# A change to a kernel

A Trainium2 kernel in Tile. Each change is traced through the code before it is run; then its result is given, and at the end why.

## The inputs

From the reference program:

~~~python
D_MODEL = 1024
BATCH = 1
SEQ = 2048
DEPTH = 1
CHUNK = 64
Q_BLOCK = 128
ROPE_THETA = 500000.0
ROPE_FRACTION = 4
LN_EPS = 1e-5
A_HEADS = 8
A_HEAD_DIM = 64
A_WIDTH = A_HEADS * A_HEAD_DIM
IDX_HEADS = 8
IDX_DIM = 32
TOPK_MAX = 256
B_HEADS = 4
B_HEAD_DIM = 64
B_WIDTH = B_HEADS * 2 * B_HEAD_DIM
MEM_LEN = 256
C_HEADS = 4
C_HEAD_DIM = 128
C_WIDTH = C_HEADS * C_HEAD_DIM
N_BRANCH = 3
DEEPNORM_ALPHA = (2.0 * DEPTH) ** 0.25
DEEPNORM_BETA = (8.0 * DEPTH) ** -0.25
IN_SPLITS = (
    A_HEADS * A_HEAD_DIM,
    A_HEAD_DIM,
    A_HEAD_DIM,
    A_WIDTH,
    IDX_HEADS * IDX_DIM,
    IDX_DIM,
    IDX_HEADS,
    B_WIDTH,
    B_WIDTH,
    B_WIDTH,
    B_WIDTH,
    C_WIDTH,
    C_WIDTH,
    N_BRANCH * D_MODEL,
)
VALUE_SPLITS = (2, 9)
IN_WIDTH = sum(IN_SPLITS)
kernel_name = 'hybrid_dsa_diffattn_memxattn_deepnorm'
_drawn_inputs = setup_inputs
def setup_inputs(seed: int = 0) -> dict:
    key = jax.random.key(seed)
    ks = jax.random.split(key, 16)
    f32 = jnp.float32
    x = jax.random.normal(ks[0], (BATCH, SEQ, D_MODEL), f32)
    mem = jax.random.normal(ks[1], (BATCH, MEM_LEN, D_MODEL), f32)
    ln_in_g = 1.0 + 0.02 * jax.random.normal(ks[2], (D_MODEL,), f32)
    ln_in_b = 0.02 * jax.random.normal(ks[3], (D_MODEL,), f32)
    col_scale = jnp.concatenate([jnp.full((s,), DEEPNORM_BETA if i in VALUE_SPLITS else 1.0, f32)
                                 for i, s in enumerate(IN_SPLITS)])
    w_in = jax.random.normal(ks[4], (DEPTH, D_MODEL, IN_WIDTH), f32) * (D_MODEL ** -0.5) * col_scale
    kv_scale = jnp.concatenate([jnp.ones((C_WIDTH,), f32), jnp.full((C_WIDTH,), DEEPNORM_BETA, f32)])
    w_mem_kv = jax.random.normal(ks[5], (DEPTH, D_MODEL, 2 * C_WIDTH), f32) * (D_MODEL ** -0.5) * kv_scale
    diff_lambda = 0.1 * jax.random.normal(ks[6], (DEPTH, 4, B_HEAD_DIM), f32)
    diff_norm_g = 1.0 + 0.02 * jax.random.normal(ks[7], (DEPTH, 2 * B_HEAD_DIM), f32)
    w_proj_a = jax.random.normal(ks[8], (DEPTH, A_WIDTH, D_MODEL), f32) * (A_WIDTH ** -0.5) * DEEPNORM_BETA
    w_proj_b = jax.random.normal(ks[9], (DEPTH, B_WIDTH, D_MODEL), f32) * (B_WIDTH ** -0.5) * DEEPNORM_BETA
    w_proj_c = jax.random.normal(ks[10], (DEPTH, C_WIDTH, D_MODEL), f32) * (C_WIDTH ** -0.5) * DEEPNORM_BETA
    w_out = jax.random.normal(ks[11], (DEPTH, D_MODEL, D_MODEL), f32) * (D_MODEL ** -0.5) * DEEPNORM_BETA
    ln_g = 1.0 + 0.02 * jax.random.normal(ks[12], (DEPTH, D_MODEL), f32)
    ln_b = 0.02 * jax.random.normal(ks[13], (DEPTH, D_MODEL), f32)
    return {'x': x, 'mem': mem, 'ln_in_g': ln_in_g, 'ln_in_b': ln_in_b, 'w_in': w_in,
            'w_mem_kv': w_mem_kv, 'diff_lambda': diff_lambda, 'diff_norm_g': diff_norm_g,
            'w_proj_a': w_proj_a, 'w_proj_b': w_proj_b, 'w_proj_c': w_proj_c, 'w_out': w_out,
            'ln_g': ln_g, 'ln_b': ln_b}
def setup_inputs(seed=0):
    import zlib
    import numpy as np
    out = dict(_drawn_inputs(seed))
    spreads = {}
    factors = {'mem': 8.0,
     'ln_in_g': 2.759,
     'w_mem_kv': 8.0,
     'diff_lambda': 15.645,
     'diff_norm_g': 64.0,
     'w_proj_a': 8.0,
     'w_proj_c': 8.0,
     'ln_g': 8.346,
     'ln_b': 7.941}
    for name, (base, spread) in spreads.items():
        noise = np.random.default_rng([zlib.crc32(name.encode()), seed]).standard_normal(out[name].shape)
        drawn = base * np.exp(spread * noise) if base else spread * noise
        out[name] = __import__('jax').numpy.asarray(drawn.astype(out[name].dtype))
    for name, factor in factors.items():
        out[name] = (out[name] * factor).astype(out[name].dtype)
    return out
~~~

## The kernel

This version passes the check below. Parts that the changes do not touch are left out, as marked.

~~~python
import math
from contextlib import ExitStack
import concourse.bass as bass
import concourse.tile as tile
from concourse import mybir
from concourse._compat import with_exitstack
from concourse.masks import make_identity
F32 = mybir.dt.float32
F32R = mybir.dt.float32r
BF16 = mybir.dt.bfloat16
F16 = mybir.dt.float16
I32 = mybir.dt.int32
# ... lines 13 to 15 left out
PSUM = bass.MemoryType.PSUM
DRAM = bass.MemoryType.DRAM
S = 2048
D = 1024
NB = S // 128
NP = NB // 2
NQ = NB // 4
KT = D // 128
# ... lines 24 to 26 left out
LAM_INIT = 0.8 - 0.6 * math.exp(0.0)
NEG = -1e30
LOW = -3e38
LAM_MAX = 1e24
PB = 4
EC = 1024
GV = 3
AHEAD = 1
EARLY = 4
WO = (1, 1)
# ... lines 37 to 42 stand in the diff
C_IQ, C_IK, C_IW = 1152, 1408, 1440
C_BQ, C_BK, C_BV, C_BG = 1448, 1960, 2472, 2984
C_CQ, C_CG, C_MG = 3496, 4008, 4520
IN_W = 7592
W_AI = 424
@with_exitstack
def tile_layer(ctx, tc, x, mem, ln_in_g, ln_in_b, w_in, w_mem_kv, diff_lambda, diff_norm_g,
               w_proj_a, w_proj_b, w_proj_c, w_out, ln_g, ln_b, rope, out):
    nc = tc.nc
    V, A, G, PE, SP = nc.vector, nc.scalar, nc.gpsimd, nc.tensor, nc.sync
    def rows(ap1d, n):
        return bass.AP(tensor=ap1d.tensor, offset=ap1d.offset, ap=[[0, 128], [1, n]])
    def split(H, L, src, eh, el):
        if eh is G:
            G.tensor_scalar(H, src, 1.0, 1.0, op0=ALU.mult, op1=ALU.mult)
        elif eh is A:
            A.copy(H, src)
        else:
            V.tensor_copy(H, src)
        el.tensor_tensor(L, src, H.bitcast(F32), op=ALU.subtract)
    def mm3(ps, lH, lL, rH, rL, start, stop):
        PE.matmul(ps, lH, rH, start=start, stop=False)
        PE.matmul(ps, lH, rL, start=False, stop=False)
        PE.matmul(ps, lL, rH, start=False, stop=stop)
# ... lines 67 to 69 left out
    ht_d = [dram(f"ht_d{b}", [128, KT, 128]) for b in range(8)]
    h_d = [dram(f"h_d{b}", [128, D]) for b in range(NB)]
    qa_d = [[dram(f"qa_d{j}_{p}", [2, 256, 256]) for p in range(NP)] for j in range(2)]
    qi_d = [[dram(f"qi_d{j}_{p}", [2, 128, 256]) for p in range(NP)] for j in range(2)]
    ka_d = dram("ka_d", [128, S])
    va_d = dram("va_d", [128, NB, 128])
    ki_d = dram("ki_d", [128, S])
    iw_d = dram("iw_d", [128, NB, 8])
    bias_d = [dram(f"bias_d{b}", [128, (b + 1) * 128], BF16) for b in range(NB)]
    qb_d = [[dram(f"qb_d{j}_{p}", [2, 256, 256]) for p in range(NP)] for j in range(2)]
    kb_d = [[dram(f"kb_d{j}_{q}", [2, 256, 512]) for q in range(NQ)] for j in range(2)]
    vb_d = [[dram(f"vb_d{j}_{p}", [2, 128, 2, 256]) for p in range(NP)] for j in range(2)]
# ... lines 82 to 84 left out
    sg_d = [[dram(f"sg_d{r}_{q}", [128, 4, 512]) for q in range(NQ)] for r in range(3)]
    tm_d = [[dram(f"tm_d{r}_{q}", [128, KT, 512]) for q in range(NQ)] for r in range(3)]
    oa_d = [dram(f"oa_d{b}", [128, 512]) for b in range(NB)]
    ob_d = [dram(f"ob_d{b}", [128, 512]) for b in range(NB)]
    mg_d = [dram(f"mg_d{p}", [128, KT, 256]) for p in range(NP)]
    const = ctx.enter_context(tc.tile_pool(name="const", bufs=1))
    idf = const.tile([128, 128], F32, name="idf")
    make_identity(nc, idf)
    idr = const.tile([128, 128], F32R, name="idr")
    V.tensor_copy(idr, idf)
    diag = const.tile([128, 128], F32, name="diag")
    V.memset(diag, 0.0)
    V.memset(diag[0:64, 64:128], NEG)
    mhalf = const.tile([128, 1], F32, name="mhalf")
    V.memset(mhalf, -0.5)
    def rstd_of(pool, dst, var, mul):
        G.tensor_scalar(dst, var, mul, EPS, op0=ALU.mult, op1=ALU.add)
        G.tensor_tensor(dst, dst, mhalf, op=ALU.pow)
    def norm_stats(pool, src, n=2):
        st = pool.tile([128, 4, 6], F32, name="st")[:, :n]
        for i in range(n):
            V.bn_stats(st[:, i], src[:, D // n * i:D // n * (i + 1)])
        mv = pool.tile([128, 2], F32, name="mv")
        V.bn_aggr(mv, st)
        rs = pool.tile([128, 1], F32, name="rs")
        rstd_of(pool, rs, mv[:, 1:2], 1.0)
        return mv[:, 0:1], rs
    def rope_apply(pool, view, nh, half, c0, p):
        w = 2 * half
        r = rp[:, 2 * p:2 * p + 2]
        ct = r[:, :, None, c0:c0 + w].to_broadcast([128, 2, nh, w])
        sn = r[:, :, None, c0 + w:c0 + w + half].to_broadcast([128, 2, nh, half])
        sp = r[:, :, None, c0 + w + half:c0 + 2 * w].to_broadcast([128, 2, nh, half])
        t = pool.tile([128, 2, nh, w], F32, name="rt", tag="rt", bufs=2)
        last_rope[0] = G.tensor_tensor(t[:, :, :, :half], view[:, :, :, half:w], sn, op=ALU.mult).ins
        G.tensor_tensor(t[:, :, :, half:w], view[:, :, :, :half], sp, op=ALU.mult)
        G.tensor_tensor(view[:, :, :, :w], view[:, :, :, :w], ct, op=ALU.mult)
        G.tensor_tensor(view[:, :, :, :w], view[:, :, :, :w], t, op=ALU.add)
    def w_view(w, r0, nk, c0, n):
        return bass.AP(tensor=w.tensor, offset=w.offset + r0 * w.shape[-1] + c0,
                       ap=[[w.shape[-1], 128], [128 * w.shape[-1], nk], [1, n]])
    def pool(name, bufs, space=None, side="left"):
        kw = {} if space is None else {"space": space}
        return tc.alloc_tile_pool(name=name, bufs=bufs, side=side, reuse_waits="tile", **kw)
    hTp = pool("hTp", 1)
    H4 = hTp.tile([128, 2, 2, KT, 512], F32R, name="H4")
# ... lines 131 to 133 left out
    def hT_of(b):
        return H4[:, b // 4 % 2, :, :, 128 * (b % 4):128 * (b % 4 + 1)]
# ... lines 136 to 138 left out
    dqs = pool("dqs", 2, PSUM)
# ... lines 140 to 143 left out
    rp = dp.tile([128, NB, 48], F32, name="rp", bufs=1)
# ... lines 145 to 151 left out
    def part_hT(h, xt, i, bank, t0):
        psp, tag, nb = bank
        ps = psp.tile([128, 4, 128], F32, name="psT", tag=tag, bufs=nb)
        for c in range(4):
            PE.transpose(ps[:, c], xt[:, c * 128:(c + 1) * 128], idf)
# ... lines 157 to 160 left out
    def prologue(b, banks):
        xt = xin[b]
        mu, rs = norm_stats(p1, xt)
        if b < 8:
            nb = p1.tile([128, 1], F32, name="nb")
            G.tensor_scalar(nb, mu, rs, -1.0, op0=ALU.mult, op1=ALU.mult)
            A.activation(xt, xt, AF.Identity, bias=nb, scale=rs)
        else:
            V.tensor_scalar(xt, xt, mu, rs, op0=ALU.subtract, op1=ALU.mult)
        (V if b < GV else G).tensor_tensor(xt, xt, gin, op=ALU.mult)
        V.tensor_tensor(xt, xt, bin_, op=ALU.add)
        SP.dma_start(h_d[b], xt)
        to_hT(hT_of(b), xt, banks)
    def save_hT(b):
        xt = p1.tile([128, KT, 128], F32, name="xt")
        h = hT_of(b).bitcast(F32)
        G.tensor_tensor(xt, h[:, 0], h[:, 1], op=ALU.add)
        SP.dma_start(ht_d[b], xt)
    def reload(b):
        xt = p1.tile([128, KT, 128], F32, name="xt")
        SP.dma_start(xt, ht_d[b])
        h = hT_of(b)
        split(h[:, 0], h[:, 1], xt, A, V)
    def heads_out(o, groups, stores):
# ... lines 185 to 189 left out
        else:
            pt = dqs.tile([128, n, 2, 128], F32, name="dpt", bufs=1)
        for u, (c0, cn) in enumerate(groups):
            for i in range(2):
                PE.transpose(pt[:cn, u, i], o[:, i, c0:c0 + cn], idf)
        for u0, u1 in ((0, 2),) if groups[-1][1] == 128 else ((0, n - 1), (n - 1, n)):
            cn = groups[u0][1]
            with tc.high_priority():
                split(e[:cn, 0, u0:u1], e[:cn, 1, u0:u1], pt[:cn, u0:u1], A, V)
        ef = e.bitcast(F32)
        for dst, src in stores(ef):
            SP.dma_start(dst, src)
    def load_win(cols, eh=G, el=G, rpool=None):
        w = dw.tile([128, 2, KT, 256], F32R, name="w")
        n = sum(c for _, c in cols)
        for i in range(2):
            if rpool is None:
                raw = dw.tile([128, 4, 256], F32, name="wr", bufs=1)
            else:
                raw = rpool.tile([128, 4, 256], F32, name="wr")
            o0 = 0
            for c0, cn in cols:
                SP.dma_start(raw[:, :, o0:o0 + cn], w_view(w_in, i * 512, 4, c0, cn))
                o0 += cn
            split(w[:, 0, 4 * i:4 * i + 4, :n], w[:, 1, 4 * i:4 * i + 4, :n], raw[:, :, :n], eh, el)
        return w
    def dense(kind, half, cols, idx, w=None):
# ... lines 217 to 232 stand in the diff
                h = hT_of(2 * p + i)
                for k in range(KT):
# ... lines 235 to 240 stand in the diff
            if half == 0 and i:
                w = xw.tile([128, 2, 4, W_AI], F32R, name="w1", bufs=1)
            else:
                w = dw.tile([128, 2, KT, 256], F32R, name="w")
                w = w.rearrange("p a k c -> p (a k c)")[:, :8 * W_AI].rearrange("p (a k c) -> p a k c", a=2, k=4)
            W.append(w)
            for c0, cols in ((0, [(C_AK, 128), (C_IQ, 128)]), (256, [(C_IQ + 128, W_AI - 256)])):
                n = sum(c for _, c in cols)
                raw = dw.tile([128, 4, 256], F32, name="wr", bufs=1)
# ... lines 250 to 253 left out
                split(w[:, 0, :, c0:c0 + n], w[:, 1, :, c0:c0 + n], raw[:, :, :n], A if half == 0 else G, G)
        for p in range(4 * half, 4 * half + 4):
            ps = [dqs.tile([128, 512], F32, name="dps") for _ in range(2)]
            for a in range(2):
                for i in range(2):
                    h = hT_of(2 * p + i)
                    for k in range(4):
                        kk = 4 * a + k
                        mm3(ps[i][:, :W_AI], h[:, 0, kk], h[:, 1, kk], W[a][:, 0, k], W[a][:, 1, k], kk == 0, kk == KT - 1)
            with tc.high_priority():
                o = [dw.tile([128, 2, 256], F32, name="do", bufs=3) for _ in range(2)]
                with tc.high_priority():
# ... lines 266 to 270 left out
    def emit_gate(kind, idx, g, q, ps):
        if kind == "cq":
            for a in range(2):
                o = dw.tile([128, 512], F32R, name="do", bufs=3)
                if a == 0:
                    A.copy(o, ps)
                    H = o
                else:
                    V.tensor_tensor(o, ps, H.bitcast(F32), op=ALU.subtract)
                SP.dma_start(cq_d[q][:, 2 * idx + g, a], o.bitcast(F32))
            return
        r, j = idx
        o = dw.tile([128, 512], F32, name="do", bufs=3)
        A.activation(o, ps, AF.Tanh, scale=0.5)
        if kind == "sg":
            V.scalar_tensor_tensor(o, o, 1.0, ps, op0=ALU.add, op1=ALU.mult)
        SP.dma_start((sg_d if kind == "sg" else tm_d)[r][q][:, 2 * j + g], o)
    def emit(kind, idx, p, ps, n, o=None):
        if kind != "bv" and o is None:
            o = dw.tile([128, 2, 256], F32, name="do", bufs=3)
        if kind == "bv":
            v = dp.tile([128, 2, 2, 2, 128], F32R, name="de", bufs=4)
            with tc.high_priority():
# ... lines 294 to 296 left out
            SP.dma_start(vb_d[idx][p].rearrange("h p i e -> p h (i e)"),
                         v.bitcast(F32).rearrange("p h i a d -> p h (i a d)"))
            return
        if ps is not None:
            with tc.high_priority():
                A.copy(o[:, :, :n], ps[:, :, :n])
        tok = slice(256 * p, 256 * p + 256)
        if kind in ("aq", "bq", "bk"):
            v = o.rearrange("p i (h d) -> p i h d", d=64)
            rope_apply(dp, v, 4, 8, 0, p)
            if kind == "bk":
                dst = kb_d[idx][p // 2][:, :, 256 * (p % 2):256 * (p % 2) + 256]
            else:
                dst = {"aq": qa_d, "bq": qb_d}[kind][idx][p]
            heads_out(o, [(0, 128), (128, 128)],
                      lambda e: [(dst.rearrange("a (u p) t -> p (a u) t", u=2), e.rearrange("p a u i t -> p (a u) (i t)"))])
        elif kind == "ai0":
# ... lines 314 to 324 left out
        else:
# ... lines 326 to 331 left out
            iwt = dp.tile([128, 2, 8], F32, name="iwt")
            V.tensor_scalar(iwt, o[:, :, 160:168], 1.0 / 16.0, None, op0=ALU.mult)
            SP.dma_start(iw_d[:, 2 * p:2 * p + 2], iwt)
    def dense_ai(half):
        for j in range(2):
            dense("aq", half, [(C_AQ + 256 * j, 256)], j, W0 if half == 0 and j == 0 else None)
        early[0] = False
        dense_ai01(half)
    def dense_b(half):
# ... lines 341 to 355 stand in the diff
        for t in range(2):
            for i in range(2):
                xt = dw.tile([128, 512], F32, name="do", bufs=3)
                SP.dma_start(xt, mem[t * 128:(t + 1) * 128, 512 * i:512 * (i + 1)])
                part_hT(hm[0], xt, i, (dqs, "dpt", 1), 128 * t)
    def dense_mem(j):
        w = dw.tile([128, 2, KT, 256], F32R, name="w")
        for i in range(2):
            raw = dw.tile([128, 4, 256], F32, name="wr", bufs=1)
            SP.dma_start(raw, w_view(w_mem_kv, i * 512, 4, 256 * j, 256))
            split(w[:, 0, 4 * i:4 * i + 4], w[:, 1, 4 * i:4 * i + 4], raw, G, G)
        ps = dqs.tile([128, 2, 256], F32, name="dps")
        for i in range(2):
            c = slice(i * 128, (i + 1) * 128)
            if j < 2:
                for k in range(KT):
                    mm3(ps[:, i], w[:, 0, k, c], w[:, 1, k, c], hm[0][:, 0, k], hm[0][:, 1, k], k == 0, k == KT - 1)
            else:
                for k in range(KT):
                    mm3(ps[:, i], hm[0][:, 0, k, c], hm[0][:, 1, k, c], w[:, 0, k], w[:, 1, k], k == 0, k == KT - 1)
        for i in range(2):
            o = dw.tile([128, 2, 256], F32R, name="do", bufs=3)
            if j < 2:
                split(o[:, 0], o[:, 1], ps[:, i], A, V)
                SP.dma_start(mk_d[:, 2 * j + i], o.bitcast(F32))
            else:
                h0 = 2 * (j - 2)
                ov = o.rearrange("p a (h d) -> p (a h d)", d=128).rearrange("p (h a d) -> p h a d", h=2, a=2)
                pv = ps[:, i].rearrange("p (h d) -> p h d", d=128)
                split(ov[:, :, 0], ov[:, :, 1], pv, A, V)
                SP.dma_start(mv_d[:, i, h0:h0 + 2].rearrange("p h a d -> p (h a d)"),
                             o.bitcast(F32).rearrange("p a c -> p (a c)"))
    for b in range(1, 8):
        load_x(b, xp)
        if b == 1:
            SP.dma_start(gin, rows(ln_in_g, D))
            SP.dma_start(bin_, rows(ln_in_b, D))
            W0 = load_win([(C_AQ, 256)], A, G, xw)
# ... lines 394 to 404 left out
    def load_ki(half):
        for p in range(4 * half, 4 * half + 4):
# ... lines 407 to 412 left out
    def topk_group(blocks):
# ... lines 414 to 417 left out
        for b in sorted(blocks, reverse=True):
            L = (b + 1) * 128
            cost = {0: (L * 1.04 + 130), 1: L * 0.833 + 280}
# ... lines 421 to 423 left out
        sall = tk.tile([128, sum(b + 1 for b in blocks) * 128], F32, name="sall")
        off = 0
        for b in blocks:
            L = (b + 1) * 128
            s = sc[b] = sall[:, off:off + L]
            off += L
            QI = []
            for j in range(2):
                qi = tk.tile([128, 4, 128], F32R, name="qi", bufs=3)
                src = qi_d[j][b // 2][:, :, (b % 2) * 128:(b % 2 + 1) * 128].rearrange("a (h d) t -> a d h t", h=4)
                for r in range(4):
                    SP.dma_start(qi.bitcast(F32)[32 * r:32 * r + 32], src[r // 2])
# ... lines 436 to 439 left out
            for h in range(8):
                for c0 in range(0, L, 512):
                    cn = min(512, L - c0)
                    ps = tq.tile([128, 512], F32, name="ips")
                    for e0 in range(0, cn, 256):
                        en = min(256, cn - e0)
                        PE.matmul(ps[:, e0:e0 + en], QI[h // 4][:, h % 4], KI[(c0 + e0) // 256][:, :en], start=True, stop=True)
# ... lines 447 to 450 left out
                    A.activation(r[:, :cn], ps[:, :cn], AF.Relu)
                    if h == 0:
                        V.tensor_scalar(s[:, c0:c0 + cn], r[:, :cn], iw[:, h:h + 1], None, op0=ALU.mult)
                    else:
                        V.scalar_tensor_tensor(s[:, c0:c0 + cn], r[:, :cn], iw[:, h:h + 1], s[:, c0:c0 + cn],
                                               op0=ALU.mult, op1=ALU.add)
            V.memset(s[0:64, L - 64:L], LOW)
# ... lines 458 to 462 left out
        for i, b in enumerate(blocks):
# ... lines 464 to 468 left out
        ja = tk.tile([128, S], BF16, name="ja", tag="ir", bufs=3)
        jd = tk.tile([128, S], BF16, name="jd", tag="ir", bufs=3)
        pf = tk.tile([128, S], F16, name="pf", tag="ir", bufs=3)
# ... lines 472 to 475 left out
        def count(i, b, t, op, dst):
            L = (b + 1) * 128
            V.tensor_scalar(jd[:, :L], sc[b], t.bitcast(F32)[:, i:i + 1], None, op0=op, op1=ALU.add,
                            accum_out=dst[:, i:i + 1])
        V.memset(thr, 0)
        for p in range(31, -1, -1):
# ... lines 482 to 486 left out
            for i, b in enumerate(blocks):
                L = (b + 1) * 128
                if on_act[b]:
                    A.activation(ja[:, :L], sc[b], AF.Sign, bias=thr.bitcast(F32)[:, i:i + 1], scale=-1.0,
# ... lines 491 to 493 left out
            V.tensor_tensor(bit, cnt, lim, op=ALU.is_le)
# ... lines 495 to 498 left out
        V.tensor_scalar(low, pre, 0xFFFF, None, op0=ALU.bitwise_and)
        V.tensor_scalar(low, low, 1, None, op0=ALU.add)
        V.tensor_scalar(car, low, 16, None, op0=ALU.logical_shift_right)
        V.tensor_scalar(low, low, 0xFFFF, None, op0=ALU.bitwise_and)
        V.tensor_scalar(cand, pre, 16, 0xFFFF, op0=ALU.logical_shift_right, op1=ALU.bitwise_and)
        V.tensor_tensor(cand, cand, car, op=ALU.add)
        V.tensor_scalar(cand, cand, 16, None, op0=ALU.logical_shift_left)
        V.tensor_tensor(cand, cand, low, op=ALU.bitwise_or)
        to_float(thr, cand)
        V.memset(cnt, 0.0)
        for i, b in enumerate(blocks):
# ... lines 510 to 512 left out
        V.tensor_tensor(bit, cnt, lim, op=ALU.is_ge)
# ... lines 514 to 517 left out
        for i, b in enumerate(blocks):
            L = (b + 1) * 128
            t = tf.bitcast(F32)[:, i:i + 1]
            e, g, m = ja[:, :L], jd[:, :L], pf.bitcast(BF16)[:, :L]
            G.tensor_scalar(e, sc[b], t, None, op0=ALU.is_equal)
            count(i, b, tf, ALU.is_gt, cnt)
            V.tensor_scalar(need[:, i:i + 1], cnt[:, i:i + 1], -1.0, float(TOPK), op0=ALU.mult, op1=ALU.add)
            V.tensor_tensor_scan(pf[:, :L], ones.to_broadcast([128, L]), e, 0.0, op0=ALU.mult, op1=ALU.add)
            V.scalar_tensor_tensor(e, pf[:, :L], need[:, i:i + 1], e, op0=ALU.is_le, op1=ALU.mult)
            V.tensor_tensor(e, e, g, op=ALU.add)
            V.tensor_scalar(m, e, -NEG, NEG, op0=ALU.mult, op1=ALU.add)
            SP.dma_start(bias_d[b], m)
    load_ki(0)
    topk_group(list(range(2, 8)))
    with tc.issue_after(rope0):
        for b in range(8):
            save_hT(b)
    dense_b(0)
    for b in range(8, NB):
        load_x(b, p1)
        with tc.high_priority():
            prologue(b, [(tq, "ips", 4)])
    dense_ai(1)
    load_ki(1)
    topk_group([8, 9, 10, 11])
    topk_group([12, 13, 14, 15])
# ... lines 544 to 552 stand in the diff
    V.tensor_tensor(dlp, dl[:, :, 0, :], dl[:, :, 1, :], op=ALU.mult)
    ds2 = const.tile([128, 2], F32, name="ds2")
    V.tensor_reduce(ds2, dlp, axis=AX.X, op=ALU.add)
    de = const.tile([128, 2], F32, name="de")
    V.tensor_scalar(ds2, ds2, 87.0, None, op0=ALU.min)
    A.activation(de, ds2, AF.Exp)
    nlam = const.tile([128, 1], F32, name="nlam")
    V.tensor_tensor(nlam, de[:, 1:2], de[:, 0:1], op=ALU.subtract)
    V.tensor_scalar(nlam, nlam, -LAM_INIT, None, op0=ALU.add)
    V.tensor_scalar(nlam, nlam, LAM_MAX, -LAM_MAX, op0=ALU.min, op1=ALU.max)
    dp.release()
    dq2.release()
# ... lines 565 to 575 stand in the diff
            PE.matmul(ps[:, :cn], q[0], k, start=True, stop=False)
            PE.matmul(ps[:, :cn], q[1], k, start=False, stop=True)
            if bias is not None:
                V.tensor_tensor_reduce(P[:, c0:c0 + cn], ps[:, :cn], bias[:, c0:c0 + cn], scale=-0.125, scalar=-LOW,
                                       op0=ALU.add, op1=ALU.min, accum_out=mx[:, col, nch:nch + 1])
                nch += 1
            else:
                last = c0 + cn == L
                n0 = cn - 128 if last else cn
                if n0:
                    V.tensor_scalar(P[:, c0:c0 + n0], ps[:, :n0], -0.125, None, op0=ALU.mult, op1=ALU.min,
                                    accum_out=mx[:, col, nch:nch + 1])
                    nch += 1
                if last:
# ... lines 590 to 650 stand in the diff
                for i in range(kn):
# ... lines 652 to 677 stand in the diff
    aps = pool("aps", 1, PSUM, "right")
    KA = apl.tile([128, S], F32R, name="KA2", bufs=1)
    SP.dma_start(KA.bitcast(F32), ka_d)
    VA = apl.tile([128, NB, 128], F32R, name="VA2", bufs=1)
    SP.dma_start(VA.bitcast(F32), va_d)
    def attn_a(b):
        L = (b + 1) * 128
        Q = []
        for j in range(2):
            q = apl.tile([128, 4, 2, 128], F32R, name="aq")
            Q.append(q)
            for a in range(2):
                src = qa_d[j][b // 2][a].rearrange("(c d) t -> d c t", d=64)[:, :, (b % 2) * 128:(b % 2 + 1) * 128]
                for d in range(2):
                    SP.dma_start(q.bitcast(F32)[d * 64:(d + 1) * 64, :, a], src)
        bias = None
        if b >= 2:
            bias = apl.tile([128, S], BF16, name="bias", bufs=1)
            SP.dma_start(bias[:, :L], bias_d[b])
        ne = -(-L // EC)
        sm = apl.tile([128, 8, ne], F32, name="asm")
        ss = apl.tile([128, 8], F32, name="ass")
        o = apl.tile([128, 8, 64], F32, name="ao", bufs=1)
        rc = apl.tile([128, 8], F32, name="arc")
        for h4 in range(2):
            os = apl.tile([128, 4, 128], F32, name="os")
            for h2 in range(2):
                mx = apl.tile([128, 2, 6], F32, name="amx")
                nm = apl.tile([128, 2], F32, name="anm")
                P = []
                for e in range(2):
                    hd = 4 * h4 + 2 * h2 + e
                    p = apl.tile([128, S], F32, name="AP", bufs=4)
                    P.append(p)
                    nch = attn_logits((Q[h4][:, hd % 4, 0], Q[h4][:, hd % 4, 1]), lambda c0, cn: KA[:, c0:c0 + cn], b, p, mx, e, bias)
                    V.tensor_reduce(nm[:, e:e + 1], mx[:, e, :nch], axis=AX.X, op=ALU.min)
                    for i, c0 in enumerate(range(0, L, EC)):
                        c1 = min(L, c0 + EC)
                        A.activation(p[:, c0:c1], p[:, c0:c1], AF.Exp, bias=nm[:, e:e + 1], scale=-1.0,
                                     accum_out=sm[:, hd, i:i + 1])
                o_ps = aps.tile([128, 2, 128], F32, name="aops", tag="ao")
                for k0 in range(0, b + 1, 2):
                    kn = min(2, b + 1 - k0)
                    pt = aps.tile([128, 2, 2, 128], F32, name="apt", bufs=2)
                    for i in range(kn):
                        for e in range(2):
                            PE.transpose(pt[:, i, e], P[e][:, (k0 + i) * 128:(k0 + i + 1) * 128], idf)
                    pr = apl.tile([128, 2, 2, 2, 128], F32R, name="apr", bufs=APR)
                    split(pr[:, 0, :kn], pr[:, 1, :kn], pt[:, :kn], A, V)
                    for i in range(kn):
                        for a in range(2):
                            PE.matmul(o_ps.rearrange("p a d -> p (a d)"), VA[:, k0 + i],
                                      pr[:, a, i].rearrange("p e q -> p (e q)"),
                                      start=(k0 + i == 0 and a == 0), stop=(k0 + i == b and a == 1))
                A.copy(os[:, 2 * h2:2 * h2 + 2], o_ps)
            ot = aps.tile([128, 4, 2, 64], F32, name="ot", tag="ao")
            for e in range(4):
                PE.transpose(ot[:, e].rearrange("p a d -> p (a d)"), os[:, e], idf)
            V.tensor_reduce(ss[:, 4 * h4:4 * h4 + 4], sm[:, 4 * h4:4 * h4 + 4], axis=AX.X, op=ALU.add)
            V.reciprocal(rc[:, 4 * h4:4 * h4 + 4], ss[:, 4 * h4:4 * h4 + 4])
            oo = o[:, 4 * h4:4 * h4 + 4]
            V.tensor_reduce(oo, ot.rearrange("p h a d -> p h d a"), axis=AX.X, op=ALU.add)
            V.tensor_tensor(oo, oo, rc[:, 4 * h4:4 * h4 + 4, None].to_broadcast([128, 4, 64]), op=ALU.mult)
# ... lines 741 to 753 stand in the diff
    yp = pool("yp", 2)
    yw = pool("yw", YT)
    yq = pool("yq", 1, PSUM)
    def load_w(dst, raws, rname, w, k0, rbufs=None):
        out = []
        for k in range(4):
            t = dst[:, k]
            for n in range(2):
                c = slice(512 * n, 512 * n + 512)
                raw = raws.tile([128, 512], F32, name=rname, bufs=rbufs)
                SP.dma_start(raw, w_view(w, (k0 + k) * 128, 1, 512 * n, 512)[:, 0])
                split(t[:, 0, c], t[:, 1, c], raw, A, V)
            out.append(t)
        return out
    def gated(pool, psp, pname, o, s, r, b, oT):
        t = slice(128 * (b % 2), 128 * (b % 2) + 128)
        SP.dma_start(s, sg_d[r][b // 4][:, :, 128 * (b % 4):128 * (b % 4) + 128])
        ps = psp.tile([128, 4, 128], F32, name=pname, bufs=2 if pname == "cps" else 1)
# ... lines 772 to 778 stand in the diff
        y = psp.tile([128, 2, 256], F32, name="yps", bufs=bufs)
        for i in range(2):
            c = slice(256 * u + 128 * i, 256 * u + 128 * i + 128)
            for k in range(4):
                mm3(y[:, i], w[k][:, 0, c], w[k][:, 1, c], oT[:, 0, k], oT[:, 1, k], k == 0, k == 3)
        with tc.high_priority():
            V.scalar_tensor_tensor(t, t, 1.0, y, op0=ALU.add, op1=ALU.mult)
    HW = H4.rearrange("p q a k t -> p q (a k t)").rearrange("p q (k a c) -> p q k a c", k=4, a=2)
    wb = load_w(HW[:, 0], yw, "yt", w_proj_b, 0)
# ... lines 788 to 793 left out
    def attn_c(b, oT):
        t0 = 128 * (b % 2)
        tok = slice(t0, t0 + 128)
        s = yp.tile([128, 4, 128], F32, name="ys")
        tok4 = slice(128 * (b % 4), 128 * (b % 4) + 128)
        SP.dma_start(s, sg_d[2][b // 4][:, :, tok4])
        mx = yp.tile([128, 4], F32, name="cmx")
        sm = yp.tile([128, 4], F32, name="csm")
        rc = yp.tile([128, 4], F32, name="crc")
        for g in range(2):
# ... lines 804 to 806 left out
            for e in range(2):
                h = 2 * g + e
                mm3(ps[:, e], cqT[:, e, 0], cqT[:, e, 1], mkT[:, h, 0], mkT[:, h, 1], True, True)
            V.tensor_reduce(mx[:, 2 * g:2 * g + 2], ps, axis=AX.X, op=ALU.max)
            V.tensor_scalar(mx[:, 2 * g:2 * g + 2], mx[:, 2 * g:2 * g + 2], -CS, None, op0=ALU.mult)
            P = yp.tile([128, 2, 256], F32, name="cP")
            for e in range(2):
                h = 2 * g + e
                A.activation(P[:, e], ps[:, e], AF.Exp, bias=mx[:, h:h + 1], scale=CS, accum_out=sm[:, h:h + 1])
            V.reciprocal(rc[:, 2 * g:2 * g + 2], sm[:, 2 * g:2 * g + 2])
            V.tensor_scalar(rc[:, 2 * g:2 * g + 2], rc[:, 2 * g:2 * g + 2], 0.5, None, op0=ALU.mult)
            for e in range(2):
                h = 2 * g + e
                G.tensor_scalar(P[:, e], P[:, e], rc[:, h:h + 1], None, op0=ALU.mult)
            pt = yq.tile([128, 2, 2, 128], F32, name="cps", bufs=2)
            for e in range(2):
                for t in range(2):
                    PE.transpose(pt[:, e, t], P[:, e, t * 128:(t + 1) * 128], idf)
            pr = yp.tile([128, 2, 2, 2, 128], F32R, name="cpr", bufs=1)
            split(pr[:, :, :, 0], pr[:, :, :, 1], pt, A, V)
            po = yq.tile([128, 2, 2, 128], F32, name="cps", bufs=2)
            for e in range(2):
                h = 2 * g + e
                for t in range(2):
                    PE.matmul(po[:, e].rearrange("p a d -> p (a d)"), mv[:, t, h, 0],
                              pr[:, e, t].rearrange("p a d -> p (a d)"), start=(t == 0), stop=False)
                    PE.matmul(po[:, e, 0], mv[:, t, h, 1], pr[:, e, t, 0], start=False, stop=(t == 1))
# ... lines 834 to 836 left out
            G.tensor_tensor(oo, oo, s[:, 2 * g:2 * g + 2], op=ALU.mult)
# ... lines 838 to 847 left out
    for p in range(NP):
# ... lines 849 to 857 left out
        for u in range(4):
            G.tensor_tensor(T[u], T[u], T[4 + u], op=ALU.add)
# ... lines 860 to 879 left out
    def accs(ap, bufs):
        return [ap.tile([128, 2, 256], F32, name="facc", bufs=bufs) for _ in range(4)]
# ... lines 882 to 897 left out
    SP.dma_start(gln, rows(ln_g, D))
    bln = fp.tile([128, D], F32, name="bln", bufs=1)
    SP.dma_start(bln, rows(ln_b, D))
    MT = {}
    def ready(p):
# ... lines 903 to 910 left out
        MT[p] = fp.tile([128, 2, KT, 256], F32R, name="fmT", bufs=AHEAD + 1)
        for u in range(4):
            H, L = (MT[p][:, a, 2 * u:2 * u + 2] for a in range(2))
            A.activation(H, acc[u], AF.Copy, scale=0.5)
            V.scalar_tensor_tensor(L, acc[u], 0.5, H.bitcast(F32), op0=ALU.mult, op1=ALU.subtract)
    def stage2(b):
# ... lines 917 to 919 left out
        nz = 4 if b == NB - 1 else 2
        for n in range(nz):
            c = slice(n * (D // nz), (n + 1) * (D // nz))
            z = fq.tile([128, 512], F32, name="fz")[:, :D // nz]
            for k in range(KT):
                mm3(z, mT[:, 0, k], mT[:, 1, k], wo[k][:, 0, c], wo[k][:, 1, c], k == 0, k == KT - 1)
            V.scalar_tensor_tensor(hh[:, c], hh[:, c], ALPHA, z, op0=ALU.mult, op1=ALU.add)
        mu, rs = norm_stats(fp, hh, nz)
        if b < NB - 1:
            V.tensor_scalar(hh, hh, mu, rs, op0=ALU.subtract, op1=ALU.mult)
            G.tensor_tensor(hh, hh, gln, op=ALU.mult)
# ... lines 931 to 933 left out
        for c in (slice(0, 512), slice(512, 1024)):
# ... lines 935 to 952 left out
def _rope_table():
# ... lines 954 to 957 left out
    for r in (16, 8):
        half = r // 2
# ... lines 960 to 991 left out
~~~

## The check

Each version is built for the chip and then run in the instruction-level simulator with its race detector on. The run must end, and the outputs must be finite and agree with the reference within bounds. A version can fail by a data race, a semaphore race, a deadlock, NaN or inf, wrong values, a read of memory that it has not written, or a refusal by the build. The simulator fills memory that was never written with NaN and refuses most reads of bytes that still belong to an earlier tile. Tile gives a tile its slot at its first write; tiles of one tag take their slots in the order in which the code first writes them, while other ready work may be reordered; a deadlock over slots is found when the kernel is built. The race detector takes semaphore waits and drains, with what follows from them, as order. Queue order serves between TensorE's matmuls and transposes, except in the row-tile case below; on another engine it does not order a compute instruction's write after an earlier compute instruction's read, whatever the distance. It also counts as data races, when nothing orders them, two engines on one PSUM bank and 32-partition quadrant, reads included; two matmuls from different row tiles of one tiling mode into one bank and quadrant; and two Pool instructions in which different Q7 cores both read or both write the same 16 partitions, the cores being counted from each operand's start partition. A wait on an engine's compute instruction covers its earlier compute instructions. Most reads of SBUF or PSUM bytes last written under another tensor's name are refused, padding included.

## Change 1, to the kernel above

~~~diff
--- before.py
+++ after.py
@@ -37,6 +37,8 @@
 YT = 8
 YO = 1
 APR = 2
+GB = (1, 11)
+FILL = (2.4, 0.14)
 SQ_SCALE = 2.0 ** -80
 SQ_LIM = 3.4028234663852886e38 * SQ_SCALE
 C_AQ, C_AK, C_AV, C_AG = 0, 512, 576, 640
@@ -217,16 +219,6 @@
         n = sum(c for _, c in cols)
         if w is None:
             w = load_win(cols, A if early[0] else G)
-        if kind in ("cq", "sg", "tm"):
-            for q in range(2 * half, 2 * half + 2):
-                for g in range(2):
-                    c = slice(g * 128, (g + 1) * 128)
-                    ps = dqs.tile([128, 512], F32, name="dps")
-                    for k in range(KT):
-                        mm3(ps, w[:, 0, k, c], w[:, 1, k, c], H4[:, q % 2, 0, k], H4[:, q % 2, 1, k], k == 0, k == KT - 1)
-                    with tc.high_priority():
-                        emit_gate(kind, idx, g, q, ps)
-            return
         for p in range(4 * half, 4 * half + 4):
             ps = dqs.tile([128, 2, 256], F32, name="dps")
             for i in range(2):
@@ -235,6 +227,18 @@
                     mm3(ps[:, i, :n], h[:, 0, k], h[:, 1, k], w[:, 0, k, :n], w[:, 1, k, :n], k == 0, k == KT - 1)
             with tc.high_priority():
                 emit(kind, idx, p, ps, n)
+    def gate_steps(kind, half, c0, idx):
+        w = load_win([(c0, 256)])
+        for q in range(2 * half, 2 * half + 2):
+            for g in range(2):
+                c = slice(g * 128, (g + 1) * 128)
+                ps = dqs.tile([128, 512], F32, name="dps")
+                for k in range(KT):
+                    mm3(ps, w[:, 0, k, c], w[:, 1, k, c], H4[:, q % 2, 0, k], H4[:, q % 2, 1, k], k == 0, k == KT - 1)
+                    if k == KT - 1:
+                        with tc.high_priority():
+                            emit_gate(kind, idx, g, q, ps)
+                    yield 0.69
     def dense_ai01(half):
         W = []
         for i in range(2):
@@ -341,15 +345,18 @@
         for kind, c0 in (("bk", C_BK), ("bv", C_BV), ("bq", C_BQ)):
             for j in range(2):
                 dense(kind, half, [(c0 + 256 * j, 256)], j)
-    def dense_g(half, between=()):
-        jobs = [("cq", C_CQ + 256 * j, j) for j in range(2)]
-        jobs += [("sg", c0 + 256 * j, (r, j)) for r, c0 in ((1, C_BG), (2, C_CG), (0, C_AG)) for j in range(2)]
-        jobs += [("tm", C_MG + 1024 * r + 256 * j, (r, j)) for r in (1, 2, 0) for j in range(4)]
+    JOBS = [("cq", C_CQ + 256 * j, j) for j in range(2)]
+    JOBS += [("sg", c0 + 256 * j, (r, j)) for r, c0 in ((1, C_BG), (2, C_CG), (0, C_AG)) for j in range(2)]
+    JOBS += [("tm", C_MG + 1024 * r + 256 * j, (r, j)) for r in (1, 2, 0) for j in range(4)]
+    def gates(half, jobs, between=()):
         between = list(between)
         for i, (kind, c0, idx) in enumerate(jobs):
-            dense(kind, half, [(c0, 256)], idx)
-            if between and i % 3 == 1:
+            yield from gate_steps(kind, half, c0, idx)
+            if between:
                 between.pop(0)()
+    def run(steps):
+        for _ in steps:
+            pass
     hm = []
     def mem_setup():
         hm.append(mp.tile([128, 2, KT, 256], F32R, name="hm"))
@@ -544,9 +551,9 @@
     tq.release()
     tk.release()
     dense_b(1)
-    g08 = const.tile([128, 128], F32, name="g08")
-    SP.dma_start(g08, rows(diff_norm_g, 128))
-    V.tensor_scalar(g08, g08, 1.0 - LAM_INIT, None, op0=ALU.mult)
+    gnb = const.tile([128, 1], F32, name="gnb")
+    SP.dma_start(gnb, diff_norm_g.rearrange("(p o) -> p o", o=1))
+    V.tensor_scalar(gnb, gnb, 0.5 * (1.0 - LAM_INIT), None, op0=ALU.mult)
     dl = p1.tile([128, 2, 2, 64], F32, name="dl", bufs=1)
     SP.dma_start(dl.rearrange("p a b c -> p (a b c)"), rows(diff_lambda, 256))
     dlp = p1.tile([128, 2, 64], F32, name="dlp", bufs=1)
@@ -565,11 +572,10 @@
     bp = pool("bp", 2, side="right")
     lgp = pool("lgp", 2, PSUM, "right")
     bs = pool("bs", 1, PSUM, "right")
-    def attn_logits(q, kt, b, P, mx, col, bias):
+    def attn_logits(q, kt, b, P, mx, col, bias, gap=None):
         L = (b + 1) * 128
         nch = 0
-        c0 = 0
-        while c0 < L:
+        for c0 in (range(0, L, 512) if gap is None else range((L - 1) // 512 * 512, -1, -512)):
             cn = min(512, L - c0)
             ps = lgp.tile([128, 512], F32, name="lg")
             k = kt(c0, cn)
@@ -590,61 +596,70 @@
                     V.tensor_tensor_reduce(P[:, L - 128:L], ps[:, n0:cn], diag, scale=-0.125, scalar=-LOW,
                                            op0=ALU.add, op1=ALU.min, accum_out=mx[:, col, nch:nch + 1])
                     nch += 1
-            c0 += cn
+            if gap is not None:
+                gap()
         return nch
     KG, VG = {}, {}
-    for hd in range(4):
-        def granule(g):
-            kg = bp.tile([128, 2, 512], F32R, name="kg", bufs=4)
-            vg = bp.tile([128, 4, 256], F32R, name="vg", bufs=4)
-            for i in range(2):
-                p = 2 * g + i
-                c = 2 * (hd % 2)
-                SP.dma_start(kg.bitcast(F32)[64 * i:64 * i + 64],
-                             kb_d[hd // 2][g][i].rearrange("(c d) t -> d c t", d=64)[:, c:c + 2])
-                SP.dma_start(vg.bitcast(F32)[:, 2 * i:2 * i + 2], vb_d[hd // 2][p][hd % 2])
-            KG[hd, g], VG[hd, g] = kg, vg
-        Q = {}
-        def load_q(p):
-            qp = Q[p] = bp.tile([128, 2, 2, 256], F32R, name="bq")
-            for a in range(2):
-                c = 2 * (hd % 2)
-                src = qb_d[hd // 2][p][a].rearrange("(c d) t -> d c t", d=64)[:, c:c + 2]
-                for d in range(2):
-                    SP.dma_start(qp.bitcast(F32)[d * 64:(d + 1) * 64, :, a], src)
-        order = list(range(NB - 1, -1, -1) if hd % 2 else range(NB))
-        load_q(order[0] // 2)
-        for g in (range(3, -1, -1) if hd % 2 else range(4)):
-            granule(g)
-        for b in order:
+    def load_k(hd, g):
+        kg = KG[hd, g] = bp.tile([128, 2, 512], F32R, name="kg", bufs=4)
+        c = 2 * (hd % 2)
+        for i in range(2):
+            SP.dma_start(kg.bitcast(F32)[64 * i:64 * i + 64],
+                         kb_d[hd // 2][g][i].rearrange("(c d) t -> d c t", d=64)[:, c:c + 2])
+    def load_v(hd, g):
+        vg = VG[hd, g] = bp.tile([128, 4, 256], F32R, name="vg", bufs=4)
+        for i in range(2):
+            SP.dma_start(vg.bitcast(F32)[:, 2 * i:2 * i + 2], vb_d[hd // 2][2 * g + i][hd % 2])
+    Q = {}
+    def load_q(hd, p):
+        qp = Q[hd, p] = bp.tile([128, 2, 2, 256], F32R, name="bq")
+        for a in range(2):
+            c = 2 * (hd % 2)
+            src = qb_d[hd // 2][p][a].rearrange("(c d) t -> d c t", d=64)[:, c:c + 2]
+            for d in range(2):
+                SP.dma_start(qp.bitcast(F32)[d * 64:(d + 1) * 64, :, a], src)
+    class unit_b:
+        def __init__(self, hd, b):
+            self.hd, self.b = hd, b
+            self.slots = 1 if b < 8 else 2
+        def logits(self, gap):
+            hd, b = self.hd, self.b
             L = (b + 1) * 128
-            if b // 2 not in Q:
-                load_q(b // 2)
-            q = Q[b // 2][:, :, :, (b % 2) * 128:(b % 2 + 1) * 128]
+            if (hd, b // 2) not in Q:
+                load_q(hd, b // 2)
+            q = Q[hd, b // 2][:, :, :, (b % 2) * 128:(b % 2 + 1) * 128]
             mx = bp.tile([128, 2, 6], F32, name="mx")
             nm = bp.tile([128, 2], F32, name="nm")
-            sm = bp.tile([128, 2], F32, name="sm")
-            P = []
+            sm = bp.tile([128, 2], F32, name="sm", bufs=4)
+            if b < 8:
+                both = bp.tile([128, 2, 1024], F32, name="P", bufs=PB)
+            P = self.P = []
             for c in range(2):
-                if b < 8 and c == 1:
-                    p = both[:, 1]
-                elif b < 8:
-                    both = bp.tile([128, 2, 1024], F32, name="P", bufs=PB)
-                    p = both[:, 0]
-                else:
-                    p = bp.tile([128, S], F32, name="P", bufs=PB)
+                p = both[:, c] if b < 8 else bp.tile([128, S], F32, name="P", bufs=PB)
                 P.append(p)
                 nch = attn_logits((q[:, c, 0], q[:, c, 1]),
-                                  lambda c0, cn: KG[hd, c0 // 512][:, c, :cn], b, p, mx, c, None)
+                                  lambda c0, cn: KG[hd, c0 // 512][:, c, :cn], b, p, mx, c, None, gap)
                 V.tensor_reduce(nm[:, c:c + 1], mx[:, c, :nch], axis=AX.X, op=ALU.min)
                 A.activation(p[:, :L], p[:, :L], AF.Exp, bias=nm[:, c:c + 1], scale=-1.0,
                              accum_out=sm[:, c:c + 1])
-            rc = bp.tile([128, 2], F32, name="rc")
+            if b % 4 == 0 and hd < 3:
+                load_k(hd + 1, b // 4)
+            rc = self.rc = bp.tile([128, 2], F32, name="rc", bufs=4)
             V.reciprocal(rc, sm)
             cf = bp.tile([128, 1], F32, name="cf")
             V.scalar_tensor_tensor(cf, sm[:, 0:1], rc[:, 1:2], nlam, op0=ALU.mult, op1=ALU.mult)
             V.scalar_tensor_tensor(P[0][:, :L], P[1][:, :L], cf, P[0][:, :L], op0=ALU.mult, op1=ALU.add)
+        def values(self, gap):
+            hd, b = self.hd, self.b
+            P = self.P
             o_ps = bs.tile([128, 2, 128], F32, name="ops")
+            def av(k0, kn, pr):
+                for i in range(kn):
+                    v = VG[hd, (k0 + i) // 4][:, (k0 + i) % 4]
+                    for a in range(2):
+                        PE.matmul(o_ps.rearrange("p a d -> p (a d)"), pr[:, a, i], v,
+                                  start=(k0 + i == 0 and a == 0), stop=(k0 + i == b and a == 1))
+            before = None
             for k0 in range(0, b + 1, 4):
                 kn = min(4, b + 1 - k0)
                 pt = bs.tile([128, 4, 128], F32, name="pt", bufs=2)
@@ -652,26 +667,60 @@
                     PE.transpose(pt[:, i], P[0][:, (k0 + i) * 128:(k0 + i + 1) * 128], idf)
                 pr = bp.tile([128, 2, 4, 128], F32R, name="pr")
                 split(pr[:, 0, :kn], pr[:, 1, :kn], pt[:, :kn], A, V)
-                for i in range(kn):
-                    v = VG[hd, (k0 + i) // 4][:, (k0 + i) % 4]
-                    for a in range(2):
-                        PE.matmul(o_ps.rearrange("p a d -> p (a d)"), pr[:, a, i], v,
-                                  start=(k0 + i == 0 and a == 0), stop=(k0 + i == b and a == 1))
+                if before is not None:
+                    av(*before)
+                before = (k0, kn, pr)
+                gap()
+            av(*before)
+            if b % 4 == 0 and hd < 3:
+                load_v(hd + 1, b // 4)
             oh = bp.tile([128, 128], F32, name="oh")
             A.copy(oh, o_ps[:, 1])
             o = bp.tile([128, 128], F32, name="o")
             V.tensor_tensor(o, o_ps[:, 0], oh, op=ALU.add)
-            V.tensor_scalar(o, o, rc[:, 0:1], None, op0=ALU.mult)
             ss = bp.tile([128, 1], F32, name="ss")
             V.scalar_tensor_tensor(oh, o, SQ_SCALE, o, op0=ALU.mult, op1=ALU.mult, accum_out=ss)
             rs = bp.tile([128, 1], F32, name="rsb")
             kp = bp.tile([128, 1], F32, name="kp")
+            rc = self.rc[:, 0:1]
+            G.tensor_scalar(ss, ss, rc, rc, op0=ALU.mult, op1=ALU.mult)
             G.tensor_scalar(rs, ss, SQ_LIM, 1.0 / (128.0 * SQ_SCALE), op0=ALU.min, op1=ALU.mult)
             rstd_of(bp, rs, rs, 1.0)
-            V.tensor_scalar(kp, ss, SQ_LIM, None, op0=ALU.is_le)
+            G.tensor_scalar(kp, ss, SQ_LIM, rc, op0=ALU.is_le, op1=ALU.mult)
             G.tensor_tensor(rs, rs, kp, op=ALU.mult)
-            V.scalar_tensor_tensor(o, o, rs, g08, op0=ALU.mult, op1=ALU.mult)
+            G.tensor_scalar(o, o, rs, None, op0=ALU.mult)
             SP.dma_start(ob_d[b][:, hd * 128:(hd + 1) * 128], o)
+    run(gates(1, JOBS))
+    for b in range(8):
+        with tc.high_priority():
+            reload(b)
+    run(gates(0, JOBS[:GB[0]]))
+    fill = gates(0, JOBS[GB[0]:GB[0] + GB[1]])
+    owed = [0.0]
+    def pump(us):
+        owed[0] += us
+        while owed[0] > 0:
+            t = next(fill, None)
+            if t is None:
+                return
+            owed[0] -= t
+    for g in range(3, -1, -1):
+        load_k(0, g)
+        load_v(0, g)
+    units = [unit_b(hd, b) for hd in range(4) for b in range(NB - 1, -1, -1)]
+    with tc.manual_schedule(engines={PE.engine}):
+        ahead = 0
+        for i, u in enumerate(units):
+            while ahead < len(units) and (ahead <= i or (ahead <= i + 2 and sum(x.slots for x in units[i:ahead + 1]) <= PB)):
+                x = units[ahead]
+                n = x.b // 4 + 1
+                share = FILL[0] + FILL[1] * (x.b + 1)
+                x.logits(lambda: pump(0.5 * share / (2 * n)))
+                ahead += 1
+            n = u.b // 4 + 1
+            share = FILL[0] + FILL[1] * (u.b + 1)
+            pump(0.2 * share)
+            u.values(lambda: pump(0.3 * share / n))
     bs.release()
     bp.release()
     apl = pool("apl", 2, side="right")
@@ -741,13 +790,10 @@
         SP.dma_start(oa_d[b], o.rearrange("p h d -> p (h d)"))
     for b in [7, 0, 6, 1, 5, 2, 4, 3, 8, 9, 10, 11, 12, 13, 14, 15]:
         attn_a(b)
-    dense_g(1)
-    for b in range(8):
-        with tc.high_priority():
-            reload(b)
+    run(fill)
     p1.release()
     mp = pool("mp", 1)
-    dense_g(0, [mem_setup] + [(lambda j=j: dense_mem(j)) for j in range(4)])
+    run(gates(0, JOBS[GB[0] + GB[1]:], [mem_setup] + [(lambda j=j: dense_mem(j)) for j in range(4)]))
     mp.release()
     dqs.release()
     dw.release()
@@ -772,7 +818,7 @@
         for c in range(4):
             PE.transpose(ps[:, c], o[:, c * 128:(c + 1) * 128], idf)
         with tc.high_priority():
-            V.scalar_tensor_tensor(s, ps, 0.5, s, op0=ALU.mult, op1=ALU.mult)
+            V.scalar_tensor_tensor(s, ps, gnb if r == 1 else 0.5, s, op0=ALU.mult, op1=ALU.mult)
             A.copy(oT[:, 0, :, t], s)
             G.tensor_tensor(oT[:, 1, :, t], s, oT[:, 0, :, t].bitcast(F32), op=ALU.subtract)
     def branch(psp, w, oT, u, t, bufs):
~~~

### Trace

**Step 1. Hunks in order.**
1. Constants `GB`, `FILL`.
2. The gate arm leaves `dense`.
3. `gate_steps` is the same work as a generator: tags `w`, `wr`, `dps`, `do`.
4. `dense_g` becomes `JOBS`, `gates`, `run`; `between` pops after every job.
5. `g08` [128,128] becomes `gnb` [128,1].
6. `attn_logits` gains `gap` and a descending chunk order.
7. Branch B is split into `logits` and `values`. Tags include `kg`, `vg`, `bq`, `P`, `sm`, `rc`, `pr`, `pt`, `ops`. Normalisation by `rc` moves into the statistics, and `ss` and `kp` work goes to `G`.
8. `run(gates(1, JOBS))`, the reloads and one half-0 job move before attention; a PE manual schedule interleaves `fill`.
9. After `attn_a`: `run(fill)`, then the remaining gates with the memory work.
10. `gated` uses `gnb` when `r == 1`.

**Step 2. Is every gate job done once, on the right hT?** `JOBS` has 2+6+12 = 20 entries. Half 1 runs all of them. Half 0 runs [0:1], [1:12] and [12:20], 20 in all. Half 1 reads `H4[:, q % 2]` for q=2,3, holding blocks 8..15, which `dense_b(1)` also used. `reload(b)` for 0..7 is traced after it and writes the same `H4` bytes from `ht_d`, stored by `save_hT` much earlier. Tile orders those writes after the half-1 reads, and half-0 gates after the writes. `p1` is still allocated at the reloads; its release now follows `run(fill)`. The last range has 8 jobs for 5 `between` entries, so `mem_setup` and j=0..3 all run, after `mp` exists.

**Step 3. Is a generator ever suspended badly?** `yield 0.69` stands outside `with tc.high_priority()`, so no priority context stays open. Fill holds 11·2·2·8 = 352 steps, 242.9 µs. The pump total is 4·(16·2.4 + 0.14·136) = 229.8 µs. Fill therefore stops unfinished, perhaps within an accumulation. Its `dps` tile is in `dqs`, not released until later, and `run(fill)` resumes with the same `ps` and `w`. The next matmul has start false. No other group uses that bank, since live PSUM tiles are padded to banks; the Trainium skill's PSUM page confines a first matmul's clearing to its own 2 KiB bank. The partial sum survives `attn_a`.

**Step 4. P slots under fixed PE order (PB = 4).** At i=0 (b=15, 2 slots), the loop issues logits 15 and 14: sum 4; b=13 would make 6. Then values 15. At i=1, units 14 and 13 make 4, and the slots of 15 are freed by work that needs no later PE step: `P[1]` by the `V.scalar_tensor_tensor` at the end of its logits, `P[0]` by transposes already earlier in PE order. Middle: b=8,7,6 is 2+1+1 = 4. At b=0 of head 0, the next units are 15 and 14 of head 1: 1+2 = 3, adding 14 makes 5 and is refused. Last: the length test stops `ahead` at 64. No logits wait on a later value step.

**Step 5. K, V and Q granules.** First `load_k(0,3..0)` and `load_v(0,3..0)` fill four slots each. Logits b=12 is the last reader of `KG[0,3]`; `load_k(1,3)` comes after both maps there. `load_v(1,3)` comes after the final `av` of values b=12. At b=0, `load_k(1,0)` precedes logits of (1,15), and `load_v(1,0)` precedes values of (1,15). Tag order 3,2,1,0 agrees with the order of freeing. Running logits ahead of values does not matter because K and V are loaded separately. `bq` has two slots; pair p replaces p+2, whose logits are already traced. For head 3 neither load happens.

**Step 6. Small tiles that now cross units.** `rc` is written in logits and read in values. At most three units are outstanding (`ahead <= i + 2`), under `bufs=4`. `sm` also has 4 and is consumed within logits. `mx`, `nm` and `cf` are consumed within logits. Growth is four more slots, 128 bytes with padding, while `g08` gives back 512.

**Step 7. PSUM and `pr`.** For b=15: pt0, pr0; pt1, pr1, av0; pt2, pr2, av1; pt3, pr3, av2; then av3. Two `pr` are live; pr2 takes the slot av0 freed before it. `pt` has two banks, each freed by its split. For b=0, only the closing `av(*before)` runs, with start at i=0,a=0 and stop at i=0,a=1. `ops` is rewritten only after the previous unit's `A.copy` and `V.tensor_tensor`, which need no later PE work. Gate groups alternate two `dps` banks freed by `emit_gate`, and `w` is reused once the job before last is finished. No cycle through a later PE instruction appears. The pools and banks are those already live together.

**Step 8. Descending chunks.** For b=5, L=768: c0 = 512, then 0. At 512, cn=256, `last`, n0=128: two `mx` columns; at 0 one more. The three minima are reduced with `:nch`. For b=15 nch is 5, within 6. `KG[hd, c0 // 512]` matches each chunk, and every column of `P` up to L is written before `Exp`. `attn_a` passes no gap and keeps ascending order.

**Step 9. Does moving `rc` change values or overflow?** Raw `o` is the normalised value times sm0. `ss` becomes raw·rc·rc, so `rs` is the same statistic; `kp` is (ss≤limit)·rc, and o·rs·kp restores the factor. With nlam at 1e24, sm0 at most 2048 and v of order 10, raw o is near 2e28; 128 squares times 2^-80 is about 4e34, finite. A small o near 1 gives 1e-24, times at least 1/2048² still about 1e-31, normal. The `kp` operand mix is an immediate plus a [128,1] fp32 pointer; `ss` takes two fp32 pointers, which share a dtype. All are in SBUF, so Pool touches no PSUM and starts at partition 0.

**Step 10. Gain moved to `gated`.** After `PE.transpose` of chunk c, the partition is the channel within head c, so `gnb[p]` is g[p] for all four heads. The factor 0.5·(1−LAM_INIT) holds the old 0.5 too. r=1 is `C_BG`, branch B. The [128,1] pointer is a legal scalar, and `ps` is the only PSUM tensor input. The flattening `"(p o) -> p o"` needs a 1-D input; the call that passes it is left out, though `mem[t * 128:..., ...]` shows the depth or batch axis is stripped for at least one input.

**Step 11. Names.** `gates`, `pump`, `share` and `n` are bound before use, and each lambda runs inside its call. `g08` has no remaining printed use.

**Step 12. Weighing.** No fault follows from the printed lines. The riskiest access is the early logits write into `P` under fixed PE order; `sum(x.slots for x in units[i:ahead + 1]) <= PB` closes it. What remains is slot behaviour of the manual schedule beside reordered engines, and the input rank. The forecast is a pass.

Verdict before the run: it passes the check (chance of passing: 80 in 100).

### Result

The version passed the check.

## Why change 1 passed

A near version produced NaN or inf:

~~~text
NonfiniteError: mv_d_174 has 131072 nan elements, 50%
~~~

From that version to this one:

~~~diff
--- before.py
+++ after.py
@@ -353,5 +353,5 @@
         for i, (kind, c0, idx) in enumerate(jobs):
             yield from gate_steps(kind, half, c0, idx)
-            if between and i % 2 == 0:
+            if between:
                 between.pop(0)()
     def run(steps):
~~~

The place that could most easily have broken is the memory work handed out between gate jobs. The list is `[mem_setup] + [(lambda j=j: dense_mem(j)) for j in range(4)]`, five entries. `gates` calls one per allowed job and silently drops whatever is left. `JOBS` has 2 + 6 + 12 = 20 entries, and `JOBS[GB[0] + GB[1]:]` leaves 8. With `if between:` jobs 0 to 4 consume all five.

With `if between and i % 2 == 0` only i = 0, 2, 4 and 6 pop: `mem_setup` and j = 0, 1, 2. `dense_mem(3)` never runs. For it `h0 = 2 * (j - 2)` is 2, so `mv_d[:, i, h0:h0 + 2]` leaves heads 2 and 3 unwritten. By that store's pattern the tensor has 128·2·4·2·128 = 262144 elements, and half is 131072, as the message says for `mv_d_174`. The keys, j = 0 and 1, were complete.

The rule is the count in the code; the NaN in unwritten memory comes from the stated check. Before the change, `i % 3 == 1` over 20 jobs gave seven chances, enough for five.

The trace in hindsight. The forecast was right. Step 2 decided it: 8 jobs against 5 `between` entries, "so `mem_setup` and j=0..3 all run". The totals recount: 352 gate steps, 242.88 µs of fill, 229.76 µs of pump. Step 12 ranked `P` as the riskiest access and did not name the job count that the near version broke, though step 2 had closed it. Step 7's claim on reuse of `w` depends on the left-out `dw` pool line, and step 10's input rank on the left-out call. The pass settles both doubts, and the manual-schedule doubt of step 12, for the simulator and build; a chip was not run.

To carry over. When a job list is cut into slices and side work is popped between jobs, count the pops that the condition allows in the slice against the entries, since an entry left over is dropped silently and its output stays unwritten.
